# A change to a kernel

A Trainium2 kernel in Tile for eight cores. Each change is traced through the code before it is run; then its result is given, and at the end why.

## The inputs

From the reference program:

~~~python
D_MODEL = 1024
BATCH = 1
SEQ = 1024
DEPTH = 1
GRID_W = 64
D_CONV = 512
CONV_WIDTH = 31
N_HEADS = 8
HEAD_DIM = 64
D_ATTN = N_HEADS * HEAD_DIM
WIN_H_MAX = 8
WIN_W = 16
N_EXPERTS = 64
TOP_K = 8
N_GROUPS = 8
TOPK_GROUPS = 4
D_EXPERT = 256
D_SHARED = 256
ROUTE_SCALE = 2.5
DISPATCH_BLOCK = 128
EPS = 1e-6
SPLITS = (D_CONV, 2 * D_CONV, 2 * D_CONV + D_ATTN, 2 * D_CONV + 2 * D_ATTN,
          2 * D_CONV + 3 * D_ATTN, 2 * D_CONV + 3 * D_ATTN + D_MODEL)
D_IN = 2 * D_CONV + 3 * D_ATTN + 2 * D_MODEL
kernel_name = 'hybrid_conformer_natten_moe_block'
_drawn_inputs = setup_float32
def setup_float32(seed: int = 0) -> dict:
    key = jax.random.key(0)
    ks = jax.random.split(key, 24)
    L = DEPTH
    f32 = jnp.float32
    def nrm(k, shape, scale):
        return jax.random.normal(k, shape, f32) * scale
    return {
        'x': nrm(ks[0], (BATCH, SEQ, D_MODEL), 1.0),
        'norm_mix_g': 1.0 + nrm(ks[1], (L, D_MODEL), 0.02),
        'w_in': nrm(ks[2], (L, D_MODEL, D_IN), D_MODEL ** -0.5),
        'q_norm_g': 1.0 + nrm(ks[3], (L, HEAD_DIM), 0.02),
        'k_norm_g': 1.0 + nrm(ks[4], (L, HEAD_DIM), 0.02),
        'rpb': nrm(ks[5], (L, N_HEADS, 2 * WIN_H_MAX - 1, 2 * WIN_W - 1), 0.5),
        'conv_dw_w': nrm(ks[6], (L, CONV_WIDTH, 1, D_CONV), CONV_WIDTH ** -0.5),
        'conv_dw_b': nrm(ks[7], (L, D_CONV), 0.02),
        'conv_ln_g': 1.0 + nrm(ks[8], (L, D_CONV), 0.02),
        'conv_ln_b': nrm(ks[9], (L, D_CONV), 0.02),
        'w_conv_out': nrm(ks[10], (L, D_CONV, D_MODEL), D_CONV ** -0.5),
        'w_attn_out': nrm(ks[11], (L, D_ATTN, D_MODEL), D_ATTN ** -0.5),
        'w_o': nrm(ks[12], (L, D_MODEL, D_MODEL), D_MODEL ** -0.5),
        'norm_ffn_g': 1.0 + nrm(ks[13], (L, D_MODEL), 0.02),
        'w_router': nrm(ks[14], (L, D_MODEL, N_EXPERTS), D_MODEL ** -0.5),
        'router_bias': nrm(ks[15], (L, N_EXPERTS), 0.01),
        'w_exp_gate': nrm(ks[16], (L, N_EXPERTS, D_MODEL, D_EXPERT), D_MODEL ** -0.5),
        'w_exp_up': nrm(ks[17], (L, N_EXPERTS, D_MODEL, D_EXPERT), D_MODEL ** -0.5),
        'w_exp_down': nrm(ks[18], (L, N_EXPERTS, D_EXPERT, D_MODEL), D_EXPERT ** -0.5),
        'w_sh_gate': nrm(ks[19], (L, D_MODEL, D_SHARED), D_MODEL ** -0.5),
        'w_sh_up': nrm(ks[20], (L, D_MODEL, D_SHARED), D_MODEL ** -0.5),
        'w_sh_down': nrm(ks[21], (L, D_SHARED, D_MODEL), D_SHARED ** -0.5),
    }
def setup_float32(seed=0):
    import zlib
    import numpy as np
    out = dict(_drawn_inputs(seed))
    spreads = {}
    factors = {'q_norm_g': 2.783, 'k_norm_g': 2.877}
    for name, (base, spread) in spreads.items():
        noise = np.random.default_rng([zlib.crc32(name.encode()), seed]).standard_normal(out[name].shape)
        drawn = base * np.exp(spread * noise) if base else spread * noise
        out[name] = __import__('jax').numpy.asarray(drawn.astype(out[name].dtype))
    for name, factor in factors.items():
        out[name] = (out[name] * factor).astype(out[name].dtype)
    return out
def setup_inputs():
    return {k: jnp.asarray(v).astype(jnp.bfloat16) for k, v in setup_float32(0).items()}
~~~

## The kernel

This version passes the check below. Parts that the changes do not touch are left out, as marked.

~~~python
import numpy as np
import ml_dtypes
from concourse import bass, mybir
from concourse.replica_groups import get_cc_xor_peer_info
BF = mybir.dt.bfloat16
F16 = mybir.dt.float16
F32 = mybir.dt.float32
ALU = mybir.AluOpType
ACTF = mybir.ActivationFunctionType
AX = mybir.AxisListType
EPS = 1e-6
BIG = 1e30
C8 = ("core_a", "core_b", "hbm")
GROUP = [list(range(8))]
CAP = 32
FULL = CAP
LAST = 5
def input_shard_spec():
    return {
        "x": (None, C8, None),
        "rpb": (None, C8, None, None),
        "conv_dw_w": (None, None, None, C8),
        "conv_dw_b": (None, C8),
    }
def kernel(tc, ins, outs):
    nc = tc.nc
    bf16np, f16np = ml_dtypes.bfloat16, np.float16
    ld = nc.sync.dma_start
    mm = nc.tensor.matmul
    V, A, G = nc.vector, nc.scalar, nc.gpsimd
    def after(inst, earlier):
        tc.add_manual_dep(inst.ins, earlier.ins.name,
                          mybir.DependencyInfo(mybir.DependencyClass.Sync, mybir.DependencyReason.DATA), reason="order")
    flow = []
    DEPTH = 3
    def bulk(out, in_):
        i = ld(out=out, in_=in_)
        if len(flow) >= DEPTH:
            after(i, flow[-DEPTH])
        flow.append(i)
        return i
    def bulk_rows(dst, src, step=128):
        k = src.shape[0] // 128
        q = step // 128
        v = src.rearrange("(k p) f -> p k f", p=128)
        for i in range(0, k, q):
            bulk(dst[:, i:i + q], v[:, i:i + q])
    def hold(trigger):
        flow.extend([trigger] * DEPTH)
    def exchange(dst, src, stream, behind=None, **pat):
        with tc.collective(replica_groups=GROUP, shared_outs=[dst], sems=1, stream=stream) as cc:
            inc = cc.remote_dma_broadcast_einops(dst, src, remote_sem=cc.sems[0], **pat)
            trigger = cc.last_trigger
            if behind is not None:
                tc.add_manual_dep(trigger.ins, behind.ins.name,
                                  mybir.DependencyInfo(mybir.DependencyClass.NoSync, mybir.DependencyReason.DATA), reason="order")
            cc.wait_inc(cc.sems[0], inc, acquire=[dst])
            return trigger
# ... lines 59 to 75 left out
    with tc.sbuf_pool(name="persist", bufs=1) as pp:
        psa_pool = tc.psum_pool(name="psa", bufs=1)
        ps = psa_pool.__enter__()
        def b1(shape, dt, name):
            return ps.tile(shape, dt, name=name, tag="b1", bufs=4)
        def b2(shape, dt, name):
            return ps.tile(shape, dt, name=name, tag="b2", bufs=2)
        xo = pp.tile([128, 1024], BF, name="xo")
        ld(out=xo[:], in_=ins["x"][0])
        gmb = pp.tile([128, 1024], BF, name="gmb")
        ld(out=gmb[:], in_=ins["norm_mix_g"][0:1, :].to_broadcast([128, 1024]))
        lda = nc.scalar.dma_start
        def const(arr, dt, name):
            t = pp.tile(list(arr.shape), dt, name=name)
            src = nc.inline_tensor(arr, name=name + "_c")
            lda(out=t[:], in_=src[:, :])
            return t
        c16 = const(np.concatenate([np.eye(128), np.tile(np.eye(64), (2, 1)), np.triu(np.ones((128, 128)), 1),
                                    np.tile(np.arange(1, CAP + 1), (128, 1))], 1).astype(f16np), F16, "c16")
        id16, i2, tri, iot = c16[:, 0:128], c16[:, 128:192], c16[:, 192:320], c16[:, 320:320 + CAP]
        pid = nc.sync.partition_id()
        ones = pp.tile([128, 128], F16, name="ones")
        G.memset(ones[:], 1.0)
        expo = pp.tile([128, 8], F32, name="expo")
        V.memset(expo[:], -0.5)
        wca = pp.tile([128, 8, 1024], BF, name="wca")
        wcv, wat = wca[:, 0:4], wca[:, 4:8]
        wo = pp.tile([128, 8, 1024], BF, name="wo")
        wsg = pp.tile([128, 8, 512], BF, name="wsg")
        wsd = pp.tile([128, 2, 1024], BF, name="wsd")
        wrt = pp.tile([128, 8, 64], BF, name="wrt")
        NPRE = 5
        weg = [pp.tile([128, 8, 512], BF, name=f"weg{e}") for e in range(NPRE)]
        wed = [pp.tile([128, 2, 1024], BF, name=f"wed{e}") for e in range(NPRE)]
        lnr = pp.tile([128, 2, 512], F16, name="lnr")
        gfb = pp.tile([128, 1024], BF, name="gfb")
        rbb = pp.tile([128, 64], BF, name="rbb")
        ctr = pp.tile([128, 8, 64], F16, name="ctr")
        atr = pp.tile([128, 8, 64], F16, name="atr")
        gr = pp.tile([128, 8, 256], F16, name="gr")
        z = pp.tile([128, 512], F16, name="z")
        zt = pp.tile([128, 512], F16, name="zt")
        zs = pp.tile([128, 512], F16, name="zs")
        cat = pp.tile([128, 8, 128], F16, name="cat")
        lnst = pp.tile([128, 16], F32, name="lnst")
        with tc.manual_schedule(engines={mybir.EngineType.PE, mybir.EngineType.DVE, mybir.EngineType.Activation}):
            with tc.sbuf_pool(name="p1", bufs=1) as p1:
                wi = p1.tile([128, 8, 576], BF, name="wi")
                win = ins["w_in"][0].rearrange("(k p) f -> p k f", p=128)
                def wcols(parts):
                    return [ld(out=wi[:, :, off:off + width], in_=win[:, :, bass.ds(pid * width + base, width)])
                            for off, base, width in parts]
                wcols(((0, 1024, 64), (64, 1536, 64), (128, 2048, 64), (192, 0, 64), (256, 512, 64)))
                cols = np.arange(64)
                cs = np.clip(cols - 8, 0, 48)
                inside = (cols[None, :] >= cs[:, None]) & (cols[None, :] < cs[:, None] + 16)
                msk = np.where(np.concatenate([inside, inside], 0), 0.0, BIG).astype(bf16np)
                flip = np.zeros((128, 128), np.float32)
                for i in range(64):
                    flip[63 - i, i] = flip[127 - i, 64 + i] = -1.0
                braw = p1.tile([128, 14, 64], BF, name="braw")
                junk = p1.tile([128, 512], F16, name="junk")
                junkv = p1.tile([128, 512], BF, name="junkv")
                ss = p1.tile([128, 2], F32, name="ss")
                A.activation(junk[:], xo[:, 0:512], ACTF.Square, scale=1.0 / 32, accum_out=ss[:, 0:1])
                V.tensor_tensor_reduce(out=junkv[:], in0=xo[:, 512:1024], in1=xo[:, 512:1024], scale=1.0 / 1024, scalar=0.0,
                                       op0=ALU.mult, op1=ALU.add, accum_out=ss[:, 1:2])
                rs = p1.tile([128, 1], F32, name="rs")
                V.tensor_scalar(rs[:], ss[:, 0:1], ss[:, 1:2], EPS, op0=ALU.add, op1=ALU.add)
                G.tensor_tensor(out=rs[:], in0=rs[:], in1=expo[:, 0:1], op=ALU.pow)
                hts, htos = [], []
                for i in range(2):
                    hx = p1.tile([128, 512], F16, name=f"hx{i}")
                    V.scalar_tensor_tensor(out=hx[:], in0=xo[:, i * 512:(i + 1) * 512], scalar=rs[:],
                                           in1=gmb[:, i * 512:(i + 1) * 512], op0=ALU.mult, op1=ALU.mult)
                    hps = b1([128, 4, 128], F16, "hps")
                    for k in range(4):
                        nc.tensor.transpose(hps[:, k, :], hx[:, k * 128:(k + 1) * 128], id16)
                    hto = p1.tile([128, 512], F16, name=f"hto{i}")
                    A.copy(hto[:], hps[:].rearrange("p k t -> p (k t)"))
                    htos.append(hto)
                    hts.append(p1.tile([128, 8, 4, 128], F16, name=f"ht{i}"))
                hd = [t[:].rearrange("p r k t -> p r (k t)") for t in hts]
                with tc.collective(replica_groups=GROUP, shared_outs=hd, sems=2, stream="A") as cc:
                    incs = []
                    for i in range(2):
                        incs.append(cc.remote_dma_broadcast_einops(hd[i], htos[i][:], remote_sem=cc.sems[i],
                                                                   repeat="R p f -> S p R f"))
                    trig = cc.last_trigger
                    for i in range(2):
                        cc.wait_inc(cc.sems[i], incs[i], acquire=[hd[i]])
                dww = p1.tile([31, 2, 64], BF, name="dww")
                for i in range(2):
                    lda(out=dww[:, i, :], in_=ins["conv_dw_w"][0, :, 0, :])
                cbf = const(np.concatenate([msk.astype(np.float32), flip, np.eye(128)[:, 0:32]], 1).astype(bf16np), BF, "cbf")
                mask, flt, idb = cbf[:, 0:64], cbf[:, 64:192], cbf[:, 192:224]
                rpd = nc.dram_tensor("rpd", [15, 160], BF)
                zz = nc.inline_tensor(np.zeros((15, 160), bf16np), name="zz_c")
                lda(out=rpd[:, 0:64], in_=zz[:, 0:64])
                lda(out=rpd[:, 95:160], in_=zz[:, 95:160])
                lda(out=rpd[:, 64:95], in_=ins["rpb"][0, 0])
                def hcol(k, lo, hi):
                    return hts[k // 4][:, lo:hi, k % 4, :]
                flow.append(trig)
                flow.extend([trig] * (DEPTH - 1))
                for h in range(2):
                    src = bass.AP(rpd, (1 - h) * 160 + 16, [[1, 64], [160, 14], [1, 64]])
                    bulk(out=braw[h * 64:(h + 1) * 64], in_=src)
                qg = p1.tile([64, 2], BF, name="qg")
                ld(out=qg[:, 0:1], in_=ins["q_norm_g"][0].unsqueeze(1))
                ld(out=qg[:, 1:2], in_=ins["k_norm_g"][0].unsqueeze(1))
                dwb0 = p1.tile([128, 1], BF, name="dwb0")
                for i in range(2):
                    ld(out=dwb0[i * 64:(i + 1) * 64, :], in_=ins["conv_dw_b"][0].unsqueeze(1))
                qgf = p1.tile([64, 1], F32, name="qgf")
                dwb = p1.tile([128, 1], F32, name="dwb")
                def warm(n, ptile):
                    for _ in range(n):
                        mm(ptile[:, 0:512], lhsT=id16, rhs=xo[:, 0:512], start=True, stop=True)
                warm(10, b2([128, 512], F32, "warm"))
                wps = b1([128, 31], F32, "wps")
                mm(wps[:], lhsT=dww[:].rearrange("p a b -> p (a b)"), rhs=idb[0:31, 0:31], start=True, stop=True)
                wtab = p1.tile([128, 17, 2], F16, name="wtab")
                V.memset(wtab[:], 0.0)
                for lo, p, j0, k0, n in ((0, 0, 1, 1, 15), (0, 1, 1, 0, 16), (64, 0, 0, 0, 16), (64, 1, 1, 1, 15)):
                    V.tensor_scalar(wtab[lo:lo + 64, j0:j0 + n, p], wps[lo:lo + 64, bass.ds(k0, n, step=2)], 0.5, None, op0=ALU.mult)
                diag = p1.tile([128, 17, 2, 64], F16, name="diag")
                V.tensor_tensor(out=diag[:].rearrange("p j q c -> p (j q) c"),
                                in0=i2.unsqueeze(1).to_broadcast([128, 34, 64]),
                                in1=wtab[:].rearrange("p j q -> p (j q)").unsqueeze(2).to_broadcast([128, 34, 64]), op=ALU.mult)
                for c in ((320, 2560, 128), (448, 3584, 128)):
                    for i in wcols((c,)):
                        after(i, flow[-DEPTH])
                        flow.append(i)
                bulk_rows(wcv, ins["w_conv_out"][0])
                bulk_rows(wat, ins["w_attn_out"][0])
                lnb = p1.tile([128, 2, 512], BF, name="lnb")
                bulk(lnb[:, 0], ins["conv_ln_g"][0:1, :].to_broadcast([128, 512]))
                bulk(lnb[:, 1], ins["conv_ln_b"][0:1, :].to_broadcast([128, 512]))
                bulk_rows(wo, ins["w_o"][0])
                bulk(gfb[:], ins["norm_ffn_g"][0:1, :].to_broadcast([128, 1024]))
                bulk(rbb[:], ins["router_bias"][0:1, :].to_broadcast([128, 64]))
                bulk(wrt[:], ins["w_router"][0].rearrange("(k p) f -> p k f", p=128))
                bulk_rows(wsg[:, :, 0:256], ins["w_sh_gate"][0], 512)
                bulk_rows(wsg[:, :, 256:512], ins["w_sh_up"][0], 512)
                bulk_rows(wsd, ins["w_sh_down"][0])
                def expert_loads(g, d, first):
                    loads = []
                    for dst, name in ((g[:, :, 0:256], "w_exp_gate"), (g[:, :, 256:512], "w_exp_up")):
                        src = ins[name][0].rearrange("e (k p) f -> p e k f", p=128)
                        for k in (0, 4):
                            loads.append((dst[:, k:k + 4], src[:, bass.ds(first, 1), k:k + 4].rearrange("p e k f -> p (e k) f")))
                    src = ins["w_exp_down"][0].rearrange("e (k p) f -> p e k f", p=128)
                    for k in range(2):
                        loads.append((d[:, k:k + 1], src[:, bass.ds(first, 1), k:k + 1].rearrange("p e k f -> p (e k) f")))
                    return loads
                def load_expert(e):
                    for dst, src in expert_loads(weg[e], wed[e], pid * 8 + e):
                        bulk(dst, src)
                load_expert(0)
                qkf = p1.tile([128, 8, 128], F32, name="qkf")
                qn = p1.tile([128, 8, 128], F16, name="qn")
                vt = p1.tile([128, 8, 64], F16, name="vt")
                qT = p1.tile([64, 1024], F16, name="qT")
                kT = p1.tile([64, 1024], F16, name="kT")
                qss = p1.tile([128, 16], F32, name="qss")
                qrs = p1.tile([128, 16], F32, name="qrs")
                aps = [b2([128, 512], F32, f"aps{h}") for h in range(2)]
                qps = [b1([128, 2, 192], F32, f"qps{pr}") for pr in range(4)]
                for kh in range(2):
                    for h in range(2):
                        for k in range(kh * 4, kh * 4 + 4):
                            mm(aps[h][:], lhsT=wi[:, k, 192:320], rhs=hcol(k, h * 4, h * 4 + 4), start=k == 0, stop=k == 7)
                    for pr in range(4):
                        for i in range(2):
                            for k in range(kh * 4, kh * 4 + 4):
                                t = pr * 2 + i
                                mm(qps[pr][:, i, :], lhsT=hcol(k, t, t + 1), rhs=wi[:, k, 0:192],
                                   start=(k == 0 and i == 0), stop=(k == 7 and i == 1), skip_group_check=True)
                u = p1.tile([128, 528], F16, name="u")
                V.memset(u[:, 0:8], 0.0)
                V.memset(u[:, 520:528], 0.0)
                for h in range(2):
                    th = p1.tile([64, 512], F16, name="th", bufs=2)
                    A.activation(th[:], aps[h][64:128], ACTF.Tanh, scale=0.5)
                    for p in range(2):
                        V.scalar_tensor_tensor(out=u[p * 64:(p + 1) * 64, 8 + h * 256:264 + h * 256],
                                               in0=th[:, bass.ds(p, 256, step=2)], scalar=1.0,
                                               in1=aps[h][0:64, bass.ds(p, 256, step=2)], op0=ALU.add, op1=ALU.mult)
                jq = p1.tile([128, 64], F32, name="jq")
                for pr in range(4):
                    sl = slice(pr * 2, pr * 2 + 2)
                    A.copy(qkf[:, sl, :], qps[pr][:, :, 0:128])
                    A.copy(vt[:, sl, :], qps[pr][:, :, 128:192])
                    for i in range(4):
                        v64 = qkf[:, pr * 2 + i // 2, (i % 2) * 64:(i % 2) * 64 + 64]
                        V.tensor_tensor_reduce(out=jq[:], in0=v64, in1=v64, scale=1.0, scalar=0.0, op0=ALU.mult, op1=ALU.add,
                                               accum_out=qss[:, pr * 4 + i:pr * 4 + i + 1])
                    s4 = slice(pr * 4, pr * 4 + 4)
                    V.tensor_scalar(qss[:, s4], qss[:, s4], 1.0 / 64, EPS, op0=ALU.mult, op1=ALU.add)
                    G.tensor_tensor(out=qrs[:, s4], in0=qss[:, s4], in1=expo[:, 0:4], op=ALU.pow)
                def norm_qk(pr):
                    sl = slice(pr * 2, pr * 2 + 2)
                    V.tensor_tensor(out=qn[:, sl, :].rearrange("p a (b d) -> p (a b) d", d=64),
                                    in0=qkf[:, sl, :].rearrange("p a (b d) -> p (a b) d", d=64),
                                    in1=qrs[:, pr * 4:pr * 4 + 4].unsqueeze(2).to_broadcast([128, 4, 64]), op=ALU.mult)
                def transpose_qk(pr):
                    tps = b1([128, 2, 128], F16, "tps")
                    for i in range(2):
                        nc.tensor.transpose(tps[:, i, :], qn[:, pr * 2 + i, :], id16)
                    cl = slice(pr * 256, pr * 256 + 256)
                    A.activation(qT[:, cl], tps[0:64].rearrange("p a b -> p (a b)"), ACTF.Copy, scale=qgf[:])
                    V.tensor_copy(kT[:, cl], tps[64:128].rearrange("p a b -> p (a b)"))
                V.scalar_tensor_tensor(out=qgf[:], in0=qg[:, 0:1], scalar=-0.125, in1=qg[:, 1:2], op0=ALU.mult, op1=ALU.mult)
                V.tensor_copy(dwb[:], dwb0[:])
                bt = p1.tile([128, 14, 64], BF, name="bt")
                for hf in range(2):
                    fps = b1([128, 7, 64], F32, "fps")
                    mm(fps[:], lhsT=flt, rhs=braw[:, hf * 7:hf * 7 + 7, :], start=True, stop=True)
                    V.tensor_tensor(out=bt[:, hf * 7:hf * 7 + 7, :], in0=fps[:],
                                    in1=mask.unsqueeze(1).to_broadcast([128, 7, 64]), op=ALU.add)
                bi = p1.tile([128, 9, 64], BF, name="bi")
                G.tensor_copy(bi[:], bt[:, 2:11, :])
                G.memset(bi[0:64, 8, :], BIG)
                G.memset(bi[64:128, 0, :], BIG)
                norm_qk(0)
                norm_qk(1)
                cps = b2([128, 512], F32, "cps")
                def conv(lo, hi):
                    for j in range(lo, hi):
                        mm(cps[:], lhsT=diag[:, j].rearrange("p q c -> p (q c)"), rhs=u[:, j:j + 512], start=j == 0, stop=j == 16)
                conv(0, 17)
                norm_qk(2)
                norm_qk(3)
                transpose_qk(0)
                transpose_qk(1)
                oa = p1.tile([128, 8, 64], F16, name="oa")
                blk = {}
                def rows(b):
                    if b < 2:
                        return 0, 8, bt[:, 6 - 2 * b:14 - 2 * b, :]
                    if b < 6:
                        return 2 * b - 4, 9, bi[:]
                    return 8, 8, bt[:, 14 - 2 * b:22 - 2 * b, :]
                def att_scores(b):
                    r0, nr, bias = rows(b)
                    n = nr * 64
                    sps = b2([128, 1024], F32, "sps")
                    mm(sps[:, 0:512], lhsT=qT[:, b * 128:(b + 1) * 128], rhs=kT[:, r0 * 64:r0 * 64 + 512], start=True, stop=True)
                    if nr == 9:
                        mm(sps[:, 512:576], lhsT=qT[:, b * 128:(b + 1) * 128], rhs=kT[:, r0 * 64 + 512:r0 * 64 + 576], start=True, stop=True)
                    sm = p1.tile([128, 576], F32, name="sm", bufs=2)
                    mn = p1.tile([128, 1], F32, name="mn", bufs=2)
                    V.tensor_tensor_reduce(out=sm[:, 0:n], in0=sps[:, 0:n], in1=bias.rearrange("p a b -> p (a b)"), scale=1.0, scalar=3e38,
                                           op0=ALU.add, op1=ALU.min, accum_out=mn[:])
                    pe = p1.tile([128, 576], F16, name="pe", bufs=3)
                    sume = p1.tile([128, 1], F32, name="sume", bufs=3)
                    A.activation(pe[:, 0:n], sm[:, 0:n], ACTF.Exp, scale=-1.0, bias=mn[:], accum_out=sume[:])
                    blk[b] = (pe, sume)
                def att_transpose(b):
                    r0, nr, _ = rows(b)
                    pe, sume = blk[b]
                    pps = b1([128, 5, 128], F16, "pps")
                    for i in range(4):
                        nc.tensor.transpose(pps[:, i, :], pe[:, i * 128:(i + 1) * 128], id16)
                    if nr == 9:
                        nc.tensor.transpose(pps[0:64, 4, :], pe[:, 512:576], id16)
                    pT = p1.tile([128, 5, 128], F16, name="pT", bufs=2)
# ... lines 344 to 346 left out
                    rec = p1.tile([128, 1], F32, name="rec", bufs=2)
                    V.reciprocal(rec[:], sume[:])
                    blk[b] = (pT, rec)
                def att_out(b):
                    r0, nr, _ = rows(b)
                    pT, rec = blk[b]
                    ops = b1([128, 64], F32, "ops")
                    for i in range(4):
                        mm(ops[:], lhsT=pT[:, i, :], rhs=vt[:, r0 // 2 + i, :], start=i == 0, stop=(i == 3 and nr == 8))
                    if nr == 9:
                        mm(ops[:], lhsT=pT[0:64, 4, :], rhs=vt[0:64, r0 // 2 + 4, :], start=False, stop=True)
                    A.activation(oa[:, b, :], ops[:], ACTF.Copy, scale=rec[:])
                gt = p1.tile([128, 8, 2, 128], F16, name="gt")
                gates = [(m, h, k) for m in range(2) for h in range(2) for k in range(8)]
                gtile = {}
                def gate_steps(n):
                    for m, h, k in gates[:n]:
                        if k == 0:
                            gtile[0] = b1([128, 512], F32, "gps")
                        gps = gtile[0]
                        mm(gps[:], lhsT=wi[:, k, 320 + m * 128:448 + m * 128], rhs=hcol(k, h * 4, h * 4 + 4),
                           start=k == 0, stop=k == 7)
                        if k == 7:
                            A.activation(gt[:, h * 4:(h + 1) * 4, m, :], gps[:].rearrange("p (a b) -> p a b", a=4), ACTF.Tanh, scale=0.5)
                    del gates[:n]
                cv = p1.tile([64, 1024], F16, name="cv")
                A.activation(cv[:, bass.ds(0, 512, step=2)], cps[0:64], ACTF.Identity, bias=dwb[0:64])
                V.tensor_scalar(cv[:, bass.ds(1, 512, step=2)], cps[64:128], dwb[64:128], None, op0=ALU.add)
                gate_steps(4)
                att_scores(0)
                transpose_qk(2)
                transpose_qk(3)
                ctp = b1([128, 8, 64], F16, "ctp")
                for j in range(8):
                    nc.tensor.transpose(ctp[:, j, :], cv[:, j * 128:(j + 1) * 128], id16[0:64, 0:64])
                ct = p1.tile([128, 8, 64], F16, name="ct")
# ... lines 383 to 387 left out
                for b in range(8):
# ... lines 389 to 393 left out
                    if b == 2:
                        V.tensor_scalar(lnr[:], lnb[:], 0.5, None, op0=ALU.mult)
                        V.bn_stats(lnst[:, 0:6], c2)
                        V.bn_aggr(lnst[:, 8:10], lnst[:, 0:6])
                        V.tensor_scalar(lnst[:, 10:11], lnst[:, 9:10], EPS, None, op0=ALU.add)
                        G.tensor_tensor(out=lnst[:, 11:12], in0=lnst[:, 10:11], in1=expo[:, 0:1], op=ALU.pow)
                    if b == 3:
# ... lines 401 to 406 left out
                    if b == 5:
                        exchange(gr[:], gt[:].rearrange("p s m t -> p s (m t)"), "C", rearrange="R p S f -> S p R f")
                        p4 = b1([128, 4, 128], F16, "p4")
                        for k in range(4):
                            nc.tensor.transpose(p4[:, k, :], zs[:, k * 128:(k + 1) * 128], id16)
# ... lines 412 to 415 left out
            with tc.sbuf_pool(name="p2", bufs=1, reuse_waits="tile") as p2:
                weg.append(p2.tile([128, 8, 512], BF, name="weg5"))
                wed.append(p2.tile([128, 2, 1024], BF, name="wed5"))
# ... lines 419 to 422 left out
                for hf in range(2):
                    yc = b1([128, 4, 128], F32, "yc")
                    for j in range(4):
                        c0 = (hf * 4 + j) * 128
                        for k in range(4):
                            mm(yc[:, j, :], lhsT=wcv[:, k, c0:c0 + 128], rhs=cat[:, k, :], start=k == 0, stop=k == 3)
                    ycs.append(yc)
                t1s = []
                for hf in range(2):
                    t1 = p2.tile([128, 4, 128], F16, name=f"t1{hf}")
                    V.scalar_tensor_tensor(out=t1[:], in0=gr[:, hf * 4:hf * 4 + 4, 0:128], scalar=1.0, in1=ycs[hf][:], op0=ALU.add, op1=ALU.mult)
                    t1s.append(t1)
                a2 = atr[:].rearrange("p r f -> p (r f)")
                p5 = b1([128, 4, 128], F16, "p5")
                for k in range(4):
                    nc.tensor.transpose(p5[:, k, :], a2[:, k * 128:(k + 1) * 128], id16)
                A.copy(cat[:, 4:8, :], p5[:])
                mT = p2.tile([128, 8, 128], F16, name="mT")
                for hf in range(2):
                    ya = b1([128, 4, 128], F32, "ya")
                    for j in range(4):
                        c0 = (hf * 4 + j) * 128
                        for k in range(4):
                            mm(ya[:, j, :], lhsT=wat[:, k, c0:c0 + 128], rhs=cat[:, 4 + k, :], start=k == 0, stop=k == 3)
                    t2 = p2.tile([128, 4, 128], F16, name="t2", bufs=2)
                    V.scalar_tensor_tensor(out=t2[:], in0=gr[:, hf * 4:hf * 4 + 4, 128:256], scalar=1.0, in1=ya[:], op0=ALU.add, op1=ALU.mult)
                    V.tensor_tensor(out=mT[:, hf * 4:hf * 4 + 4, :], in0=t1s[hf][:], in1=t2[:], op=ALU.add)
                i64f = p2.tile([128, 64], F32, name="i64f")
                G.iota(i64f[:], pattern=[[1, 64]], base=0, channel_multiplier=0, allow_small_or_imprecise_dtypes=True)
                rbh = p2.tile([128, 64], F32, name="rbh")
                V.tensor_scalar(rbh[:], rbb[:], 0.5, None, op0=ALU.add)
                x2 = p2.tile([128, 1024], F32, name="x2")
                x2g = p2.tile([128, 1024], F16, name="x2g")
                h2T = p2.tile([128, 8, 128], F16, name="h2T")
                xps = [b2([128, 512], F32, f"xps{n}") for n in range(2)]
                ss2 = p2.tile([128, 2], F32, name="ss2")
                junk2 = p2.tile([128, 512], F16, name="junk2")
                for n in range(2):
                    for j in range(8):
                        mm(xps[n][:], lhsT=mT[:, j, :], rhs=wo[:, j, n * 512:(n + 1) * 512], start=j == 0, stop=j == 7)
                for n in range(2):
                    hs = slice(n * 512, (n + 1) * 512)
                    V.scalar_tensor_tensor(out=x2[:, hs], in0=xps[n][:], scalar=0.5, in1=xo[:, hs], op0=ALU.mult, op1=ALU.add)
                    A.activation(junk2[:], x2[:, hs], ACTF.Square, scale=1.0 / 32, accum_out=ss2[:, n:n + 1])
                    V.tensor_tensor(out=x2g[:, hs], in0=x2[:, hs], in1=gfb[:, hs], op=ALU.mult)
                    h2p = b1([128, 4, 128], F16, "h2p")
                    for k in range(4):
                        nc.tensor.transpose(h2p[:, k, :], x2g[:, n * 512 + k * 128:n * 512 + (k + 1) * 128], id16)
                    A.activation(h2T[:, n * 4:n * 4 + 4], h2p[:], ACTF.Copy, scale=0.5)
                s1 = p2.tile([128, 1], F32, name="s1")
                V.tensor_scalar(s1[:], ss2[:, 0:1], ss2[:, 1:2], EPS, op0=ALU.add, op1=ALU.add)
                r2 = p2.tile([128, 1], F32, name="r2")
                G.tensor_tensor(out=r2[:], in0=s1[:], in1=expo[:, 0:1], op=ALU.pow)
                lps = b1([128, 64], F32, "lps")
                for k in range(8):
                    mm(lps[:], lhsT=h2T[:, k, :], rhs=wrt[:, k, :], start=k == 0, stop=k == 7)
                sc = p2.tile([128, 64], F32, name="sc")
                A.activation(sc[:], lps[:], ACTF.Tanh, scale=r2[:])
                wtile = b1([128, 512], F32, "warm2")
                warm(11, wtile)
                h2 = p2.tile([128, 1024], BF, name="h2")
                bs = p2.tile([128, 64], F32, name="bs")
                V.scalar_tensor_tensor(out=bs[:], in0=sc[:], scalar=0.5, in1=rbh[:], op0=ALU.mult, op1=ALU.add)
                m8 = p2.tile([128, 8, 8], F32, name="m8")
                for g in range(8):
                    V.max(out=m8[:, g, :], in_=bs[:, g * 8:(g + 1) * 8])
                gs = p2.tile([128, 8], F32, name="gs")
                V.tensor_tensor(out=gs[:], in0=m8[:, :, 0], in1=m8[:, :, 1], op=ALU.add)
                g8 = p2.tile([128, 8], F32, name="g8")
                V.max(out=g8[:], in_=gs[:])
                V.tensor_scalar(gs[:], gs[:], g8[:, 3:4], -BIG, op0=ALU.is_lt, op1=ALU.mult)
                V.tensor_tensor(out=bs[:].rearrange("p (g e) -> p g e", g=8), in0=bs[:].rearrange("p (g e) -> p g e", g=8),
                                in1=gs[:].unsqueeze(2).to_broadcast([128, 8, 8]), op=ALU.add)
                V.max(out=g8[:], in_=bs[:])
                sel = p2.tile([128, 64], F16, name="sel")
                V.tensor_scalar(sel[:], bs[:], g8[:, 7:8], None, op0=ALU.is_ge)
                V.tensor_scalar(h2[:], x2g[:], r2[:], None, op0=ALU.mult)
                pos = b1([128, 2, 64], F32, "pos")
                mm(pos[:, 0], lhsT=tri, rhs=sel[:], start=True, stop=True)
                mm(pos[:, 1], lhsT=ones[:], rhs=sel[:], start=True, stop=True)
                warm(3, wtile)
                pm1 = p2.tile([128, 64], F16, name="pm1")
                V.scalar_tensor_tensor(out=pm1[:], in0=pos[:, 0], scalar=1.0, in1=sel[:], op0=ALU.add, op1=ALU.mult)
                psa_pool.__exit__(None, None, None)
                psb_pool = tc.psum_pool(name="psb", bufs=1, reuse_waits="tile")
                ps2 = psb_pool.__enter__()
                def bm(shape, dt, name):
                    return ps2.tile(shape, dt, name=name, tag="m", bufs=4)
                acc = [ps2.tile([128, 512], F32, name=f"acc{n}") for n in range(2)]
                gp, up = (ps2.tile([128, 2, 256], F32, name=n) for n in ("gp", "up"))
                xrs = [p2.tile([128, 8, 8, CAP], BF, name=f"xr{i}")[:] for i in range(2)]
                xrs.append(wca[:, 6:8].rearrange("p a f -> p (a f)").rearrange("p (r k a) -> p r k a", r=8, k=8))
                yrs = [p2.tile([128, 2, 1024], F16, name=f"yr{i}")[:] for i in range(2)]
# ... lines 516 to 518 left out
                def onehot(e):
                    oh = p2.tile([128, 8, CAP], BF, name="oh", bufs=3)
                    V.tensor_tensor(out=oh[:], in0=iot.unsqueeze(1).to_broadcast([128, 8, CAP]),
                                    in1=pm3[:, :, e:e + 1].to_broadcast([128, 8, CAP]), op=ALU.is_equal)
                    ohs[e] = oh
                def dispatch(e):
                    oh = ohs[e]
                    xs = p2.tile([128, 8, 8, CAP], BF, name="xs", bufs=2)
                    for k2 in range(4):
                        xp = bm([128, 2, 256], F32, "xp")
                        for i in range(2):
                            k = k2 * 2 + i
                            mm(xp[:, i, :], lhsT=h2[:, k * 128:(k + 1) * 128], rhs=oh[:].rearrange("p s a -> p (s a)"), start=True, stop=True)
                        dst = xs[:, :, k2 * 2:k2 * 2 + 2, :].rearrange("p s k a -> p k s a")
                        src = xp[:].rearrange("p k (s a) -> p k s a", s=8)
# ... lines 534 to 542 left out
                def weigh(e):
                    woh = p2.tile([128, 8, CAP], F16, name="woh", bufs=2)
                    V.tensor_tensor(out=woh[:], in0=ohs[e][:], in1=wt3[:, :, e:e + 1].to_broadcast([128, 8, CAP]), op=ALU.mult)
                    ohs[e] = woh
                def weigh_t(e):
                    wps2 = bm([128, 2, 128], F16, "wps2")
                    for b in range(2):
                        nc.tensor.transpose(wps2[:, b, :], ohs[e][:].rearrange("p s (a b) -> p b (s a)", b=2)[:, b, :], id16)
                    woT = p2.tile([128, 2, 128], F16, name="woT", bufs=4)
                    A.copy(woT[:], wps2[:])
                    state[e].append(woT)
                def shapes(e):
                    return [nc.tensor.shape_register(4 + (e % 2) * 2 + i) for i in range(2)]
                def set_shapes(e):
                    ne = nc.tensor.value_load(most[0:1, e:e + 1], min_val=1, max_val=CAP)
                    nc.tensor.move_shape(shapes(e), [[(1, ne), (8 * CAP, 8)], [(1, ne), (CAP, 8)]])
                def expert_up(e):
                    xr = state[e][0]
                    rin, rout = shapes(e)
                    for t, c in ((gp, 0), (up, 256)):
                        for f in range(2):
                            o = t[:, f, :].rearrange("p (s a) -> p s a", a=CAP).shape_from_register(rout)
                            for k in range(8):
                                mm(o, lhsT=weg[e][:, k, c + f * 128:c + (f + 1) * 128], rhs=xr[:, :, k, :].shape_from_register(rin),
                                   start=k == 0, stop=k == 7)
                    th = p2.tile([128, 2, 256], F16, name="eth", bufs=2)
                    A.activation(th[:], gp[:], ACTF.Tanh, scale=0.5)
                    sg = p2.tile([128, 2, 256], F32, name="esg", bufs=2)
                    V.scalar_tensor_tensor(out=sg[:], in0=th[:], scalar=1.0, in1=gp[:], op0=ALU.add, op1=ALU.mult)
                    ac = p2.tile([128, 2, 8, CAP], F16, name="eac", bufs=3)
                    V.tensor_tensor(out=ac[:].rearrange("p f s a -> p f (s a)"), in0=sg[:], in1=up[:], op=ALU.mult)
                    state[e].append(ac)
                def expert_down(e, behind):
                    ac = state[e][1]
                    av = ac[:].rearrange("p f s (a b) -> p f b (s a)", b=2)
                    y = p2.tile([128, 2, 1024], F16, name="y", bufs=2)
                    yr = yrs[e % 3]
                    for b in range(2):
                        for n in range(2):
                            yp = bm([128, 512], F32, "yp")
                            for f in range(2):
                                mm(yp[:], lhsT=av[:, f, b, :], rhs=wed[e][:, f, n * 512:(n + 1) * 512], start=f == 0, stop=f == 1)
                            if n == 0:
                                A.copy(y[:, b, 0:512], yp[:])
# ... lines 587 to 590 left out
                def combine(e):
                    woT, yr = state[e][2], state[e][3]
                    for n in range(2):
                        for b in range(2):
                            mm(acc[n][:], lhsT=woT[:, b, :], rhs=yr[:, b, n * 512:(n + 1) * 512], start=False, stop=False,
                               skip_group_check=True)
                cov = p2.tile([128, 64], F32, name="cov")
                over = p2.tile([128, 1], F32, name="over")
                overi = p2.tile([128, 1], mybir.dt.int32, name="overi")
                V.scalar_tensor_tensor(out=cov[:], in0=pos[:, 1], scalar=float(FULL), in1=ones[:, 0:64], op0=ALU.is_gt, op1=ALU.mult, accum_out=over[:])
                onehot(0)
                cnt = p2.tile([128, 64], F32, name="cnt")
                A.copy(cnt[:], pos[:, 1])
                cntr = p2.tile([128, 8, 8], F32, name="cntr")
                exchange(cntr[:], cnt[:].rearrange("p (s e) -> p s e", s=8), "C", rearrange="R p S f -> S p R f")
                V.tensor_copy(overi[:, 0:1], over[:])
                most = p2.tile([128, 8], mybir.dt.int32, name="most")
# ... lines 608 to 611 left out
                mostf = p2.tile([128, 8], F32, name="mostf")
                V.tensor_reduce(mostf[:], cntr[:].rearrange("p r e -> p e r"), axis=AX.X, op=ALU.max)
                V.tensor_scalar(most[:], mostf[:], 1.0, float(CAP), op0=ALU.max, op1=ALU.min)
                wsum = p2.tile([128, 1], F32, name="wsum")
                wt = p2.tile([128, 64], F32, name="wt")
# ... lines 617 to 619 left out
                wt16 = p2.tile([128, 64], F16, name="wt16")
                V.tensor_scalar(wt16[:], wt[:], wsum[:], 1.25, op0=ALU.mult, op1=ALU.mult)
                hr2 = p2.tile([128, 1], F32, name="hr2")
# ... lines 623 to 626 left out
                for k in range(8):
                    mm(sgu[:], lhsT=h2T[:, k, :], rhs=wsg[:, k, :], start=k == 0, stop=k == 7)
                onehot(2)
                set_shapes(0)
                sth = p2.tile([128, 256], F16, name="sth")
                sg = p2.tile([128, 256], F32, name="sg")
                sact = p2.tile([128, 256], F16, name="sact")
                sT = p2.tile([128, 2, 128], F16, name="sT")
                flag = nc.values_load(overi[0:1, 0:1], min_val=0, max_val=64)
                with tc.If(flag > 0):
                    wov = p2.tile([128, 64], F32, name="wov")
                    V.scalar_tensor_tensor(out=wov[:], in0=pm1[:], scalar=float(FULL), in1=wt16[:], op0=ALU.is_gt, op1=ALU.mult)
                    jo = p2.tile([128, 64], F32, name="jo")
                    mx = p2.tile([128, 8], F32, name="mx")
                    ix = p2.tile([128, 8], mybir.dt.uint32, name="ix")
                    ixf = p2.tile([128, 1], F32, name="ixf")
                    wcol = p2.tile([128, 1], F32, name="wcol")
                    with tc.For_i(0, flag, 1):
                        V.max(out=mx[:], in_=cov[:])
                        V.max_index(out=ix[:], in_max=mx[:], in_values=cov[:])
                        V.tensor_copy(ixf[:], ix[:, 0:1])
                        V.tensor_scalar(jo[:], i64f[:], ixf[:], None, op0=ALU.is_equal)
                        which = nc.sync.value_load(ix[0:1, 0:1], min_val=0, max_val=63)
                        og, od_ = weg[3], wed[3]
# ... lines 651 to 655 left out
                        for k in range(8):
                            mm(ogu, lhsT=h2T[:, k, :], rhs=og[:, k, :], start=k == 0, stop=k == 7)
                        A.activation(sth[:], ogu[:, 0:256], ACTF.Tanh, scale=r2[:])
                        V.scalar_tensor_tensor(out=sg[:], in0=sth[:], scalar=1.0, in1=ogu[:, 0:256], op0=ALU.add, op1=ALU.mult)
# ... lines 660 to 664 left out
                        for n in range(2):
                            oy = bm([128, 512], F32, "oy")
                            for f in range(2):
                                mm(oy[:], lhsT=sT[:, f, :], rhs=od_[:, f, n * 512:(n + 1) * 512], start=f == 0, stop=f == 1)
                            hs = slice(n * 512, (n + 1) * 512)
                            V.scalar_tensor_tensor(out=x2[:, hs], in0=oy[:], scalar=wcol[:], in1=x2[:, hs], op0=ALU.mult, op1=ALU.add)
# ... lines 671 to 677 left out
                for e in range(LAST):
# ... lines 679 to 686 left out
                    if e == 0:
                        for f in range(2):
                            for n in range(2):
                                mm(acc[n][:], lhsT=sT[:, f, :], rhs=wsd[:, f, n * 512:(n + 1) * 512], start=f == 0, stop=False,
                                   skip_group_check=True)
                    weigh_t(e)
                    if e >= 2:
# ... lines 694 to 717 left out
                def down_piece(q):
                    for i, e in enumerate(fin):
                        av = state[e][1][:].rearrange("p f s (a b) -> p f b (s a)", b=2)
                        yp = bm([128, 2, 256], F32, "yl")
                        for b in range(2):
                            for f in range(2):
                                mm(yp[:, b, :], lhsT=av[:, f, b, :], rhs=wed[e][:, f, q * 256:(q + 1) * 256], start=f == 0, stop=f == 1)
                        if (q * ne + i) % 2 == 0:
                            A.copy(ylast[q][:, i * 2:i * 2 + 2], yp[:])
                        else:
                            V.tensor_copy(ylast[q][:, i * 2:i * 2 + 2], yp[:])
                    exchange(yrlast[q], ylast[q], "AB"[q % 2], rearrange="R (S a) g f -> S (R a) g f")
                def combine_piece(q):
                    n, lo = q // 2, (q % 2) * 256
                    for i, e in enumerate(fin):
                        for b in range(2):
                            mm(acc[n][:, lo:lo + 256], lhsT=state[e][2][:, b, :], rhs=yrlast[q][:, i * 2 + b, :], start=False,
                               stop=e == 7 and b == 1, skip_group_check=True)
                    V.tensor_tensor(out=outp[q], in0=acc[n][:, lo:lo + 256], in1=x2[:, q * 256:(q + 1) * 256], op=ALU.add)
                for q in range(4):
                    down_piece(q)
# ... lines 739 to 741 left out
                for q in range(1, 4):
                    warm(1, wps3)
                    combine_piece(q)
                dsts = [weg[0][:].rearrange("p a f -> p (a f)")[:, h * 2048:(h + 1) * 2048].rearrange("p (r f) -> p r f", r=8)
# ... lines 746 to 749 left out
                for q in range(4):
                    ld(out=od[:, 1:8, q * 256:(q + 1) * 256], in_=dsts[q][:, 1:8])
                    ld(out=od[:, 0, q * 256:(q + 1) * 256], in_=outp[q])
                psb_pool.__exit__(None, None, None)
~~~

## The check

Each version is built for the chip and then run in the instruction-level simulator with its race detector on. The run must end, and the outputs must be finite and agree with the reference within bounds. A version can fail by a data race, a semaphore race, a deadlock, NaN or inf, wrong values, a read of memory that it has not written, or a refusal by the build. The simulator fills memory that was never written with NaN and refuses most reads of bytes that still belong to an earlier tile. Tile gives a tile its slot at its first write; tiles of one tag take their slots in the order in which the code first writes them, while other ready work may be reordered; a deadlock over slots is found when the kernel is built.

## Change 1, to the kernel above

~~~diff
--- before.py
+++ after.py
@@ -192,17 +192,8 @@
                 def warm(n, ptile):
                     for _ in range(n):
                         mm(ptile[:, 0:512], lhsT=id16, rhs=xo[:, 0:512], start=True, stop=True)
-                warm(10, b2([128, 512], F32, "warm"))
-                wps = b1([128, 31], F32, "wps")
-                mm(wps[:], lhsT=dww[:].rearrange("p a b -> p (a b)"), rhs=idb[0:31, 0:31], start=True, stop=True)
-                wtab = p1.tile([128, 17, 2], F16, name="wtab")
-                V.memset(wtab[:], 0.0)
-                for lo, p, j0, k0, n in ((0, 0, 1, 1, 15), (0, 1, 1, 0, 16), (64, 0, 0, 0, 16), (64, 1, 1, 1, 15)):
-                    V.tensor_scalar(wtab[lo:lo + 64, j0:j0 + n, p], wps[lo:lo + 64, bass.ds(k0, n, step=2)], 0.5, None, op0=ALU.mult)
-                diag = p1.tile([128, 17, 2, 64], F16, name="diag")
-                V.tensor_tensor(out=diag[:].rearrange("p j q c -> p (j q) c"),
-                                in0=i2.unsqueeze(1).to_broadcast([128, 34, 64]),
-                                in1=wtab[:].rearrange("p j q -> p (j q)").unsqueeze(2).to_broadcast([128, 34, 64]), op=ALU.mult)
+                wwarm = b2([128, 512], F32, "warm")
+                warm(13, wwarm)
                 for c in ((320, 2560, 128), (448, 3584, 128)):
                     for i in wcols((c,)):
                         after(i, flow[-DEPTH])
@@ -252,6 +243,17 @@
                                 t = pr * 2 + i
                                 mm(qps[pr][:, i, :], lhsT=hcol(k, t, t + 1), rhs=wi[:, k, 0:192],
                                    start=(k == 0 and i == 0), stop=(k == 7 and i == 1), skip_group_check=True)
+                    if kh == 0:
+                        wps = wwarm[:, 0:31]
+                        mm(wps, lhsT=dww[:].rearrange("p a b -> p (a b)"), rhs=idb[0:31, 0:31], start=True, stop=True)
+                        wtab = p1.tile([128, 17, 2], F16, name="wtab")
+                        V.memset(wtab[:], 0.0)
+                        for lo, p, j0, k0, n in ((0, 0, 1, 1, 15), (0, 1, 1, 0, 16), (64, 0, 0, 0, 16), (64, 1, 1, 1, 15)):
+                            V.tensor_scalar(wtab[lo:lo + 64, j0:j0 + n, p], wps[lo:lo + 64, bass.ds(k0, n, step=2)], 0.5, None, op0=ALU.mult)
+                        diag = p1.tile([128, 17, 2, 64], F16, name="diag")
+                        V.tensor_tensor(out=diag[:].rearrange("p j q c -> p (j q) c"),
+                                        in0=i2.unsqueeze(1).to_broadcast([128, 34, 64]),
+                                        in1=wtab[:].rearrange("p j q -> p (j q)").unsqueeze(2).to_broadcast([128, 34, 64]), op=ALU.mult)
                 u = p1.tile([128, 528], F16, name="u")
                 V.memset(u[:, 0:8], 0.0)
                 V.memset(u[:, 520:528], 0.0)
~~~

### Trace

1. The diff, hunk by hunk.
 - Hunk 1 removes `warm(10, b2([128, 512], F32, "warm"))`. It adds `wwarm = b2([128, 512], F32, "warm")` and `warm(13, wwarm)`: PSUM tag `b2`, three more matmuls.
 - Hunk 1 also removes `wps = b1([128, 31], F32, "wps")`, one tile of tag `b1`, with its matmul, the `wtab` memset, four `V.tensor_scalar` and the `diag` product.
 - Hunk 2 puts that block back inside `for kh in range(2)`, under `if kh == 0:`, after the `aps` and `qps` matmuls of that trip. `wps` is now `wwarm[:, 0:31]`, a view in a `b2` tile. No semaphore, DMA or collective is edited by hand.

2. `warm(13, wwarm)`. The body is `mm(ptile[:, 0:512], lhsT=id16, rhs=xo[:, 0:512], start=True, stop=True)`. Each of the 13 trips writes 512 fp32, 2 KiB, one bank, with a start flag. `id16` is a slice of `c16`, loaded by `const`; `xo` is loaded by the first `ld`. Nothing reads the warm values, so three more repeats change time only.

3. Is the new `wps` operand legal? `wwarm[:, 0:31]` is 31 fp32 of one bank, 124 bytes from the tile's start. The matmul has `lhsT` of 31 partitions by 128 columns and `rhs=idb[0:31, 0:31]`, so its output is [128, 31], as before. It carries `start=True`, so it overwrites the warm sums in columns 0 to 30; the Trainium skill's PSUM page says that a first matmul clears the bits over the bank and then overwrites. The reads `wps[lo:lo + 64, bass.ds(k0, n, step=2)]` reach column 1 + 2·14 = 29 or 0 + 2·15 = 30, inside 31. Values and bounds are sound.

4. Who writes `wtab`, `diag`, `dww`, `idb` before their readers? `dww` and `cbf` are loaded earlier in the text. `wtab` is zeroed by `V.memset(wtab[:], 0.0)` and then filled in the same block; `diag` is made right after. The first reader of `diag` is `conv(0, 17)`, after the `kh` loop and after `norm_qk(1)`. The block runs at `kh` = 0, so the definition comes before the use, and the Python names exist.

5. Tag `b1`, `bufs=4`, with `wps` gone. First writes run `hps`, `hps`, `qps0`, `qps1`, `qps2`, `qps3`. The two `hps` take two slots, `qps0` and `qps1` the other two. `qps2` needs the first `hps` slot, whose last reader is `A.copy(hto[:], ...)`. That copy sits far earlier on the Activation queue and feeds the exchange that `hcol` needs anyway. Next, `tps` or `fps` waits for a `qps` tile, read by `A.copy(qkf...)` and `A.copy(vt...)`, both earlier in the text than `fps`. This tag has only lost demand.

6. Tag `b2`, `bufs=2`. Tiles in order of first write: `wwarm`, `aps[0]`, `aps[1]`, then `cps`, `sps`, and later `xps[0]`, `xps[1]`. The largest is `sps`, [128, 1024] fp32, 4 KiB, so each slot is two banks; two slots take four banks and the four `b1` slots take the other four. There is no third `b2` slot, nor spare PSUM.

7. Slots by hand.
 - `warm(13, wwarm)` makes the first write of `wwarm`: slot 0 taken, slot 1 free.
 - `kh` = 0, `h` = 0, `k` = 0: `mm(aps[h][:], ...)` makes the first write of `aps[0]`: slot 1 taken, none free.
 - `kh` = 0, `h` = 0, `k` = 1 to 3: further writes to `aps[0]`.
 - `kh` = 0, `h` = 1, `k` = 0: the first write of `aps[1]`. It needs a slot. The candidates are slot 0, once `wwarm` is released, and slot 1, once `aps[0]` is released.

8. Can `aps[0]` be released by then? Its accumulation ends at `kh` = 1 with `stop=k == 7`, and its last readers are the `A.activation(th[:], aps[h][64:128], ...)` and `V.scalar_tensor_tensor(out=u...)` after the whole `kh` loop. Those lie behind the blocked matmul. Slot 1 is out.

9. Can `wwarm` be released by then? A release depends on all accessors of the tile. Before the change the last accessor was the tenth warm matmul, earlier on the tensor queue, so slot 0 came free. Now the accessors include `mm(wps, lhsT=dww...)` and the four `V.tensor_scalar(..., wps[...])`. These stand under `if kh == 0:` after the `h` loop and after the 32 `qps` matmuls of that trip. Hence slot 0 is free only after a matmul that comes later than the blocked one.

10. Might that later matmul run ahead of the blocked one? `mm(wps, ...)` itself needs only `dww`, `idb` and the warm tile, so a free scheduler could pick it. But the whole section stands in `with tc.manual_schedule(engines={mybir.EngineType.PE, mybir.EngineType.DVE, mybir.EngineType.Activation})`, which by its name and engine list keeps the tensor queue in the written order. Then the `aps[1]` matmul waits for the release of `wwarm`, the release waits for the `wps` matmul and its Vector readers, and the `wps` matmul stands behind the `aps[1]` matmul. The cycle closes, with no dependence on timing. Opening `aps` as Python tiles early does not help, since the slot is given at the first write.

11. Remaining places. On the Vector queue the block now stands before `V.memset(u[:, 0:8], 0.0)`, and its readers wait only for the `wps` matmul; that order alone makes no second cycle. The `wcols` and `bulk` loads keep their `after(i, flow[-DEPTH])` chain; the removed block held none of its links. SBUF tiles are the same ones in pool `p1`, so no space grows.

12. Weighing. Values, bounds, operands and `b1` all close. The one fault is the third simultaneous `b2` tile: `wwarm`, `aps[0]` and `aps[1]` are live together with two slots, and `wwarm`'s release lies behind `aps[1]`'s first write on one ordered queue. It arises while the kernel is scheduled, so it should come before any simulation. The forecast is a slot deadlock found at the build; the remaining doubt is whether the manual schedule would let the `wps` matmul pass.

Verdict before the run: it deadlocks (chance of passing: 4 in 100).

### Result

The version deadlocked.

~~~text
concourse.bass_interp.DeadlockException: Deadlock detected!
Tile aps1_261 (needed by I-270, InstMatmult from kernel.py::239) is waiting for a slot of tag 'b2' of pool 'psa' (bufs=2); all of that tag's slots are held by aps0_260, warm_203.
If the tiles on a line above must be live at the same time, raise bufs= for their tag or give some of them another tag.
Core 0, ins I-271, InstMatmult from kernel.py::239 deadlocked waiting for instruction I-270, InstMatmult from kernel.py::239 to start in instruction I-271
Core 0, ins I-272, InstMatmult from kernel.py::239 deadlocked waiting for instruction I-271, InstMatmult from kernel.py::239 to start in instruction I-272
Core 0, ins I-274, InstMatmult from kernel.py::244 deadlocked waiting for instruction I-273, InstMatmult from kernel.py::239 to start in instruction I-274
Core 0, ins I-275, InstMatmult from kernel.py::244 deadlocked waiting for instruction I-274, InstMatmult from kernel.py::244 to start in instruction I-275
Core 0, ins I-276, InstMatmult from kernel.py::244 deadlocked waiting for instruction I-275, InstMatmult from kernel.py::244 to start in instruction I-276
Core 0, ins I-279, InstMatmult from kernel.py::244 deadlocked waiting for instruction I-278, InstMatmult from kernels/tile_own_b
~~~

## Trying a fix

Steps 7 to 10 found this fault: aps1_261, needed by I-270 at kernel.py::239, waits for tag 'b2' (bufs=2), held by aps0_260 and warm_203. I-271 onward queue behind it. The printed message is cut. Both one-bank aps halves fit one two-bank slot.

~~~diff
--- before.py
+++ after.py
@@ -232,10 +232,10 @@
                 qss = p1.tile([128, 16], F32, name="qss")
                 qrs = p1.tile([128, 16], F32, name="qrs")
-                aps = [b2([128, 512], F32, f"aps{h}") for h in range(2)]
+                aps = b2([128, 1024], F32, "aps")
                 qps = [b1([128, 2, 192], F32, f"qps{pr}") for pr in range(4)]
                 for kh in range(2):
                     for h in range(2):
                         for k in range(kh * 4, kh * 4 + 4):
-                            mm(aps[h][:], lhsT=wi[:, k, 192:320], rhs=hcol(k, h * 4, h * 4 + 4), start=k == 0, stop=k == 7)
+                            mm(aps[:, h * 512:(h + 1) * 512], lhsT=wi[:, k, 192:320], rhs=hcol(k, h * 4, h * 4 + 4), start=k == 0, stop=k == 7)
                     for pr in range(4):
                         for i in range(2):
@@ -260,9 +260,9 @@
                 for h in range(2):
                     th = p1.tile([64, 512], F16, name="th", bufs=2)
-                    A.activation(th[:], aps[h][64:128], ACTF.Tanh, scale=0.5)
+                    A.activation(th[:], aps[64:128, h * 512:(h + 1) * 512], ACTF.Tanh, scale=0.5)
                     for p in range(2):
                         V.scalar_tensor_tensor(out=u[p * 64:(p + 1) * 64, 8 + h * 256:264 + h * 256],
                                                in0=th[:, bass.ds(p, 256, step=2)], scalar=1.0,
-                                               in1=aps[h][0:64, bass.ds(p, 256, step=2)], op0=ALU.add, op1=ALU.mult)
+                                               in1=aps[0:64, bass.ds(h * 512 + p, 256, step=2)], op0=ALU.add, op1=ALU.mult)
                 jq = p1.tile([128, 64], F32, name="jq")
                 for pr in range(4):
~~~

The warm tile and one two-bank aps tile fill the two slots, so no first write waits inside the loop. The halves lie in separate banks, so neither start flag clears the other's bits. PSUM stays at eight banks. Later, cps takes the warm slot and sps the aps slot, both released by earlier work. The remaining risk is two accumulation groups open in one tile, or a left-out line; both look small. Chance of passing: 88 in 100.

The patched version passed the check.

The run confirms that the build and the check pass with one two-bank `aps` tile beside the warm tile; the patched version was not run on a chip. The patch cures the fault and keeps the whole change, including `wps` in the warm tile. It gives up separate release of the `aps` halves: their slot comes free only after the readers of both. No other printed place needs the same repair.

## Why change 1 failed

The deciding rule is that a tag has `bufs` slots, and a tile keeps its slot until its last accessor has finished. Before the change the last accessor of the warm tile was a warm matmul, ahead of every `aps` write on the tensor queue. Its slot therefore came free for the second `aps` tile without waiting for any later instruction.

On a chip. The build stops while the instructions are being ordered, so no program exists and nothing reaches a chip.

The trace in hindsight. Steps 7 to 10 decided it, and they hold. Step 10 read the order of the tensor queue from the name and engine list of `manual_schedule`, which left the doubt in step 12. The message settles that doubt: I-274, a `qps` matmul, waits for I-273, an `aps[1]` matmul, to start, although the two write different tiles. The patched version passed, so the check found no second fault behind the first.

To carry over. When a late use is added to a tile that was dead early, list the first writes of its tag between the old and new last accessor on an ordered queue, and count whether the tag's slots can hold every tile then live.
